# A change to a kernel

A Trainium2 kernel in Tile. Each change is traced through the code before it is run; then its result is given, and at the end why.

## The inputs

From the reference program:

~~~python
D_MODEL = 1024
BATCH = 1
SEQ = 2048
DEPTH = 1
GRID_W = 64
HEAD_DIM = 64
NA_HEADS = D_MODEL // 256
NA_WIDTH = NA_HEADS * HEAD_DIM
NA_KR_MAX = 8
NA_KC = 16
MLA_HEADS = D_MODEL // 128
MLA_NOPE = 64
MLA_ROPE = 32
MLA_V = 64
MLA_Q_RANK = 384
MLA_KV_RANK = 256
MLA_WIDTH = MLA_HEADS * MLA_V
ROPE_THETA = 10000.0
Q_BLOCK = 128
CONV_WIDTH = D_MODEL // 4
CONV_K = 3
D_MIX = NA_WIDTH + MLA_WIDTH + CONV_WIDTH
D_IN = 3 * NA_WIDTH + MLA_Q_RANK + MLA_KV_RANK + MLA_ROPE + 3 * CONV_WIDTH
OUT_GROUPS = D_MIX // HEAD_DIM
D_FF = -(-8 * D_MODEL // (3 * 256)) * 256
EPS = 1e-6
kernel_name = 'hybrid_na_mla_shortconv_encoder'
_drawn_inputs = setup_inputs
def setup_inputs(seed: int = 0) -> dict:
    key = jax.random.key(seed)
    ks = jax.random.split(key, 24)
    f32 = jnp.float32
    def dense(k, shape, fan_in, mult=1.0):
        return jax.random.normal(k, shape, f32) * (mult * fan_in ** -0.5)
    def gain(k, shape):
        return 1.0 + 0.05 * jax.random.normal(k, shape, f32)
    def small(k, shape, s):
        return s * jax.random.normal(k, shape, f32)
    L = DEPTH
    return {
        'x': jax.random.normal(ks[0], (BATCH, SEQ, D_MODEL), f32),
        'c': jax.random.normal(ks[1], (BATCH, D_MODEL), f32),
        'positions': jnp.broadcast_to(jnp.arange(SEQ, dtype=jnp.int32), (BATCH, SEQ)),
        'norm1_g': gain(ks[2], (L, D_MODEL)),
        'norm2_g': gain(ks[3], (L, D_MODEL)),
        'w_ada': dense(ks[4], (L, D_MODEL, 6 * D_MODEL), D_MODEL, 0.5),
        'b_ada': small(ks[5], (L, 6 * D_MODEL), 0.02),
        'w_in': dense(ks[6], (L, D_MODEL, D_IN), D_MODEL),
        'na_q_g': gain(ks[7], (L, HEAD_DIM)),
        'na_k_g': gain(ks[8], (L, HEAD_DIM)),
        'na_rpb': small(ks[9], (L, NA_HEADS, 2 * NA_KR_MAX - 1, 2 * NA_KC - 1), 0.05),
        'mla_q_a_g': gain(ks[10], (L, MLA_Q_RANK)),
        'mla_kv_a_g': gain(ks[11], (L, MLA_KV_RANK)),
        'mla_w_uq': dense(ks[12], (L, MLA_Q_RANK, MLA_HEADS * (MLA_NOPE + MLA_ROPE)), MLA_Q_RANK),
        'mla_w_ukv': dense(ks[13], (L, MLA_KV_RANK, MLA_HEADS * (MLA_NOPE + MLA_V)), MLA_KV_RANK),
        'mla_qn_g': gain(ks[14], (L, MLA_NOPE)),
        'mla_kn_g': gain(ks[15], (L, MLA_NOPE)),
        'mla_qr_g': gain(ks[16], (L, MLA_ROPE)),
        'mla_kr_g': gain(ks[17], (L, MLA_ROPE)),
        'conv_w': dense(ks[18], (L, CONV_K, CONV_WIDTH), CONV_K),
        'conv_b': small(ks[19], (L, CONV_WIDTH), 0.02),
        'out_norm_g': gain(ks[20], (L, D_MIX)),
        'w_out': dense(ks[21], (L, D_MIX, D_MODEL), D_MIX),
        'w_gu': dense(ks[22], (L, D_MODEL, 2 * D_FF), D_MODEL),
        'w_down': dense(ks[23], (L, D_FF, D_MODEL), D_FF),
    }
def setup_inputs(seed=0):
    import zlib
    import numpy as np
    out = dict(_drawn_inputs(seed))
    spreads = {}
    factors = {'norm1_g': 3.715,
     'norm2_g': 4.034,
     'na_q_g': 8.0,
     'na_k_g': 8.0,
     'na_rpb': 8.0,
     'mla_q_a_g': 8.0,
     'mla_kv_a_g': 5.076,
     'mla_qn_g': 8.0,
     'mla_kn_g': 8.0,
     'mla_qr_g': 8.0,
     'mla_kr_g': 8.0,
     'conv_b': 64.0,
     'out_norm_g': 4.079}
    for name, (base, spread) in spreads.items():
        noise = np.random.default_rng([zlib.crc32(name.encode()), seed]).standard_normal(out[name].shape)
        drawn = base * np.exp(spread * noise) if base else spread * noise
        out[name] = __import__('jax').numpy.asarray(drawn.astype(out[name].dtype))
    for name, factor in factors.items():
        out[name] = (out[name] * factor).astype(out[name].dtype)
    return out
~~~

## The kernel

This version passes the check below. Parts that the changes do not touch are left out, as marked.

~~~python
import math
from collections import deque
from contextlib import ExitStack
from functools import partial
import numpy as np
import concourse.bass as bass
import concourse.tile as tile
from concourse import mybir
from concourse.masks import make_identity
from concourse._compat import with_exitstack
F32 = mybir.dt.float32
F32R = mybir.dt.float32r
BF16 = mybir.dt.bfloat16
I32 = mybir.dt.int32
AF = mybir.ActivationFunctionType
ALU = mybir.AluOpType
AX = mybir.AxisListType
ET = mybir.EngineType
PSUM = bass.MemoryType.PSUM
DRAM = bass.MemoryType.DRAM
P = 128
T = 2048
D = 1024
KD = D // P
CH = 512
NCH = T // CH
NTT = CH // P
HD = 64
NAH = 4
MH = 8
NOPE = 64
ROPE = 32
QKD = NOPE + ROPE
QR = 384
KVR = 256
FF = 2816
NFF = FF // P
EPS = 1e-6
GW = 64
NEG = -1.0e30
MAGIC = 12582912.0
C_BADA = 0
C_C = 48
C_N1 = 56
C_N2 = 64
C_ON = 72
C_CB = 80
C_CW = 82
C_QA = 88
C_KVA = 91
C_NQ = 93
C_NK = 94
C_QN = 95
C_KN = 96
NCOL = 97
RWIN = [(0, 11), (4, 15), (12, 15), (20, 12)]
CWIN = [(0, 24), (8, 32), (24, 32), (40, 24)]
RCAT = [0, 1, 1, 2]
CCAT = [0, 1, 1, 2]
BCOL = {}
# ... lines 61 to 66 left out
NBC = _o
@with_exitstack
def encoder_trunk(ctx: ExitStack, tc: tile.TileContext, x, cols, pos, inv, rg, ind, sel, b_ada, w_ada, w_adat, crow, w_in, w_conv3,
# ... lines 70 to 72 left out
    dma = nc.sync.dma_start
    const = ctx.enter_context(tc.tile_pool(name="const", bufs=1))
    dram = ctx.enter_context(tc.tile_pool(name="dram", bufs=1, space=DRAM))
    def scratch(shape, name):
        return dram.tile(shape, F32, name=name)
# ... lines 78 to 85 left out
    nqh, nql = scratch([NAH * HD, T], "nqh"), scratch([NAH * HD, T], "nql")
    nkhd, nkld = scratch([NAH * HD, T], "nkhd"), scratch([NAH * HD, T], "nkld")
    nvt = scratch([T, NAH * HD], "nvt")
    ident = const.tile([P, P], F32, name="ident")
    make_identity(nc, ident)
    mh = const.tile([P, 16], F32, name="mh")
    g.memset(mh, -0.5)
    ones_f = const.tile([P, P], F32, name="ones_f")
    g.memset(ones_f, 1.0)
    ones_r = const.tile([P, 2], F32R, name="ones_r")
    g.memset(ones_r.bitcast(F32), 1.0)
    colt = const.tile([P, NCOL], F32, name="colt")
    dma(colt, cols)
    a1 = const.tile([P, KD], F32, name="a1")
    b1 = const.tile([P, KD], F32, name="b1")
    a2 = const.tile([P, KD], F32, name="a2")
    b2 = const.tile([P, KD], F32, name="b2")
    g1b = const.tile([P, D], F32, name="g1b")
    g2b = const.tile([P, D], F32, name="g2b")
    gnq = const.tile([P, 1], F32, name="gnq")
    v.tensor_scalar(gnq, colt[:, C_NQ:C_NQ + 1], HD ** -0.5, None, ALU.mult)
    cact = const.tile([P, KD], F32, name="cact")
    s.activation(cact, colt[:, C_C:C_C + KD], AF.Silu)
    def rstd(dst, ssq, n, inv_n):
        g.tensor_scalar(dst, ssq, inv_n, EPS, ALU.mult, ALU.add)
        g.tensor_tensor(out=dst, in0=dst, in1=mh[:, 0:1].broadcast_to([P, n]), op=ALU.pow)
    with ExitStack() as c1:
        mk = lambda name, bufs, **kw: c1.enter_context(tc.tile_pool(name=name, bufs=bufs, reuse_waits="tile", **kw))
# ... lines 114 to 128 left out
        def bank_mm():
            return banks["mm"].tile([P, CH], F32, name="mm")
        def bank_tp():
            return banks["tp"].tile([P, CH], F32, name="tp")
        def rstd_n(dst, ssq, n, inv_n):
            t = small.tile([P, 32], F32, name="nt")
            u = small.tile([P, 32], F32, name="nu")
            v.tensor_scalar(t[:, :n], ssq, inv_n, EPS, ALU.mult, ALU.add)
            s.activation(u[:, :n], t[:, :n], AF.Sqrt)
            v.reciprocal(u[:, :n], u[:, :n])
            w = small.tile([P, 32], F32, name="nw")
            v.tensor_tensor(out=w[:, :n], in0=u[:, :n], in1=u[:, :n], op=ALU.mult)
            v.scalar_tensor_tensor(w[:, :n], w[:, :n], -0.5, t[:, :n], ALU.mult, ALU.mult)
            v.scalar_tensor_tensor(dst, w[:, :n], 1.5, u[:, :n], ALU.add, ALU.mult)
        def ada_load(i, f, e):
            wt = ada.tile([P, D], F32, name="wt")
            r0 = (2 * i + e) * D + f * P
            dma(wt, w_adat[r0:r0 + P])
            return wt
        def ada_cols(i, f, wt, e, a_, b_, gcol):
            su = small.tile([P, 1], F32, name="su")
            v.scalar_tensor_tensor(wt, wt, 1.0, cb, ALU.mult, ALU.mult, accum_out=su)
            b0 = C_BADA + (3 * i + e) * KD + f
            if e == 0:
                v.tensor_tensor(out=b_[:, f:f + 1], in0=su, in1=colt[:, b0:b0 + 1], op=ALU.add)
            else:
                v.scalar_tensor_tensor(a_[:, f:f + 1], su, 1.0, colt[:, b0:b0 + 1], ALU.add, ALU.add)
                v.tensor_tensor(out=a_[:, f:f + 1], in0=a_[:, f:f + 1], in1=colt[:, gcol + f:gcol + f + 1], op=ALU.mult)
        def ada_rows(dst, c0, j):
            js = slice(j * CH, (j + 1) * CH)
            st = {}
            def load(k0):
                if k0 == 0:
                    dma(dst[:, js], b_ada[:, c0 + j * CH:c0 + (j + 1) * CH].broadcast_to([P, CH]))
                    st["acc"] = adacc.tile([P, CH], F32, name="acc")
                acc = st["acc"]
                wt = ada.tile([P, 2, CH], F32, name="wt")
# ... lines 166 to 172 left out
            def put():
                ps = bank_tp()
                pe.matmul(ps, ones_f, st["acc"], start=True, stop=True)
                v.tensor_tensor(out=dst[:, js], in0=dst[:, js], in1=ps, op=ALU.add)
            return [partial(load, k0) for k0 in range(0, KD, 2)] + [lambda: None, lambda: None, put]
        NT = T // P
        qta = tabs.tile([P, NT, ROPE], F32, name="qta")
        qtb = tabs.tile([P, NT, ROPE], F32, name="qtb")
        kta = tabs.tile([P, NT, ROPE], F32, name="kta")
        ktb = tabs.tile([P, NT, ROPE], F32, name="ktb")
        def rope_tables():
            neg = tm.tile([1, T], F32, name="neg", tag="qk")
            g.memset(neg, -1.0)
            dma(krh[ROPE:ROPE + 1, :], neg)
            posi = small.tile([P, NT], I32, name="posi", bufs=1)
            dma(posi, pos)
            posf = small.tile([P, NT], F32, name="posf", bufs=1)
            v.tensor_copy(posf, posi)
            invt = small.tile([P, 16], F32, name="invt", bufs=1)
            dma(invt, inv.broadcast_to([P, 16]))
            rgt = tm.tile([P, 2 * ROPE], F32, name="rgt", tag="qrr")
            dma(rgt, rg.broadcast_to([P, 2 * ROPE]))
            ang = tm.tile([P, NT, 16], F32, name="ang", tag="qn")
            v.tensor_tensor(out=ang, in0=posf[:, :, None].broadcast_to([P, NT, 16]),
                            in1=invt[:, None, :].broadcast_to([P, NT, 16]), op=ALU.mult)
            rn = tm.tile([P, NT, 16], F32, name="rn", tag="qrp")
# ... lines 199 to 207 left out
            sn = tm.tile([P, NT, 16], F32, name="sn", tag="qr2")
            cs = tm.tile([P, NT, 16], F32, name="cs", tag="kr2")
# ... lines 210 to 220 left out
        def split_w(raw, kk, n, eng=v):
            hi = wh.tile([P, 2, CH], F32R, name="whi")
            lo = wh.tile([P, 2, CH], F32R, name="wlo")
            s.activation(hi[:, :kk, :n], raw[:, :kk, :n], AF.Copy)
            eng.tensor_tensor(out=lo[:, :kk, :n], in0=raw[:, :kk, :n], in1=hi[:, :kk, :n].bitcast(F32),
                              op=ALU.subtract)
            return hi, lo
        def load_raw(parts):
            raw = wr.tile([P, 2, CH], F32, name="raw")
            for off, w, ap in parts:
                dma(raw[:, :ap.shape[0] // P, off:off + w], ap.rearrange("(k p) n -> p k n", p=P))
            return raw
        stream, loaded, split, taken = [], [], [], [0]
        def load_upto(n):
            while len(loaded) < min(n, len(stream)):
                loaded.append(load_raw(stream[len(loaded)][0]))
        def split_upto(n, eng=v):
            while len(split) < min(n, len(stream)):
                _, kk, w = stream[len(split)]
                split.append(split_w(loaded[len(split)], kk, w, eng))
        def weights_next():
            i = taken[0]
            taken[0] += 1
            load_upto(i + 5)
            split_upto(i + 3)
            return split[i]
        side, slow, ticks = deque(), deque(), [0]
        def tick():
            if side:
                side.popleft()()
            ticks[0] += 1
            if slow and ticks[0] % 2 == 0:
                slow.popleft()()
        def later(n):
            side.extend([lambda: None] * n)
        def tok_major(ps, hT, nk, n, k, hi, lo):
            first, last = k == 0, k == nk - 1
            th, tl = hT[k]
            def low(t):
                pe.matmul(ps[t][:, :n], tl[:, t * P:(t + 1) * P], hi, start=False, stop=last)
# ... lines 261 to 266 left out
            if not last:
                for t in range(NTT):
                    low(t)
        def steps(nk):
            ks = [0] + list(range(nk % 2 or 2, nk + 1, 2))
            return [(a, b - a) for a, b in zip(ks, ks[1:])]
        def proj(hT, nk, n, before=None):
            ps = [bank_mm() for _ in range(NTT)]
            for k0, kk in steps(nk):
                hi, lo = weights_next()
                for k in range(kk):
                    if before:
                        before(k0 + k)
                    tok_major(ps, hT, nk, n, k0 + k, hi[:, k, :n], lo[:, k, :n])
                    tick()
            return ps
        def transposes(src, w):
            tp = bank_tp()
            for t in range(NTT):
                pe.transpose(out=tp[:w, t * P:(t + 1) * P], in_=src(t), identity=ident)
            return tp
        def split_scaled(tp, hi, lo, gcol, w=P):
            s.activation(hi, tp, AF.Copy, scale=gcol)
            v.scalar_tensor_tensor(lo, tp, gcol, hi.bitcast(F32), ALU.mult, ALU.subtract)
        def cols_of(w, c0, n):
            return lambda k0, kk: [(0, n, w[k0 * P:(k0 + kk) * P, c0:c0 + n])]
        def load_x(c, t, xt):
            xx = xp.tile([P, D], F32, name="xx")
            dma(xx, x[c * CH + t * P:c * CH + (t + 1) * P, :])
            xt.append(xx)
        def stats_x(xt):
            ssx = small.tile([P, NTT], F32, name="ssx")
            for t in range(NTT):
                junk = junkp.tile([P, D], BF16, name="junk", tag="sq", bufs=2)
                s.activation(junk, xt[t], AF.Square, accum_out=ssx[:, t:t + 1])
            rx = small.tile([P, NTT], F32, name="rx")
            rstd_n(rx, ssx, NTT, 1.0 / D)
            return rx
        def scale_x(xt, rx, c0=0, c1=D):
            for t in range(NTT):
                v.tensor_scalar(xt[t][:, c0:c1], xt[t][:, c0:c1], rx[:, t:t + 1], None, ALU.mult)
        def flip_x(xt, f):
            return transposes(lambda t: xt[t][:, f * P:(f + 1) * P], P)
        def modulate(tp, hT, f, eng):
            th = hp.tile([P, CH], F32R, name="hh")
            tl = hp.tile([P, CH], F32R, name="hl")
            s.activation(th, tp, AF.Identity, scale=a1[:, f:f + 1], bias=b1[:, f:f + 1])
            hf = junkp.tile([P, CH], F32, name="hf", bufs=2)
            v.tensor_scalar(hf, tp, a1[:, f:f + 1], b1[:, f:f + 1], ALU.mult, ALU.add)
            eng.tensor_tensor(out=tl, in0=hf, in1=th.bitcast(F32), op=ALU.subtract)
            hT.append((th, tl))
        def p_cq(c, ps):
            cq = tm.tile([P, NTT, QR], F32, name="cq")
            ss = small.tile([P, NTT], F32, name="ssq")
            for t in range(NTT):
                junk = junkp.tile([P, D], BF16, name="junk", tag="sq", bufs=2)
                v.tensor_copy(cq[:, t], ps[t][:, :QR])
                s.activation(junk[:, :QR], cq[:, t], AF.Square, accum_out=ss[:, t:t + 1])
            rs = small.tile([P, NTT], F32, name="rsq")
            rstd_n(rs, ss, NTT, 1.0 / QR)
            for t in range(NTT):
                v.tensor_scalar(cq[:, t], cq[:, t], rs[:, t:t + 1], None, ALU.mult)
            return cq
        def t_cq(c, cq, cqT):
            def flip(k):
                tp = transposes(lambda t: cq[:, t, k * P:(k + 1) * P], P)
                th = latq.tile([P, CH], F32R, name="cqh")
                tl = latq.tile([P, CH], F32R, name="cql")
                split_scaled(tp, th, tl, colt[:, C_QA + k:C_QA + k + 1])
                cqT.append((th, tl))
            side.extend(partial(flip, k) for k in range(QR // P))
        NKV = KVR + ROPE
        def p_ckv(c, hT):
            ps = proj(hT, KD, NKV)
            ckv = tm.tile([P, NTT, NKV], F32, name="ckv")
            ss = small.tile([P, 2 * NTT], F32, name="ssk")
            for t in range(NTT):
                junk = junkp.tile([P, D], BF16, name="junk", tag="sq", bufs=2)
# ... lines 345 to 348 left out
            rs = small.tile([P, 2 * NTT], F32, name="rsk")
# ... lines 350 to 354 left out
            kr = tm.tile([P, NTT, ROPE], F32, name="kr")
            kr2 = tm.tile([P, NTT, ROPE], F32, name="kr2")
# ... lines 357 to 363 left out
        def t_ckv(c, a, ckvT):
            ckv, kr = a
            csl = slice(c * CH, (c + 1) * CH)
            def flip(k):
                tp = transposes(lambda t: ckv[:, t, k * P:(k + 1) * P], P)
                th = lat.tile([P, CH], F32R, name="ckh")
                tl = lat.tile([P, CH], F32R, name="ckl")
                split_scaled(tp, th, tl, colt[:, C_KVA + k:C_KVA + k + 1])
                ckvT.append((th, tl))
            def flip_r():
                tp = transposes(lambda t: kr[:, t], ROPE)
                eh = ev.tile([P, CH], F32R, name="eh")
                el = ev.tile([P, CH], F32R, name="el")
                s.activation(eh[:ROPE], tp[:ROPE], AF.Copy)
                v.tensor_tensor(out=el[:ROPE], in0=tp[:ROPE], in1=eh[:ROPE].bitcast(F32), op=ALU.subtract)
                dma(krh[:ROPE, csl], eh[:ROPE].bitcast(F32))
                dma(krl[:, csl], el[:ROPE].bitcast(F32))
            side.extend([partial(flip, 0), partial(flip, 1), flip_r])
        def heads_norm(ps):
            qk = tm.tile([P, NTT, CH], F32, name="qk")
            ss = small.tile([P, NTT, 8], F32, name="ssn")
            for t in range(NTT):
                s.activation(qk[:, t], ps[t], AF.Copy)
                sq = junkp.tile([P, CH], F32, name="sq", tag="sq", bufs=2)
                s.activation(sq, qk[:, t], AF.Square)
                v.reduce_sum(ss[:, t], sq.rearrange("p (h d) -> p h d", d=HD), axis=AX.X)
            rs = small.tile([P, NTT, 8], F32, name="rsn")
# ... lines 391 to 396 left out
        def p_nqk(c, hT):
            return heads_norm(proj(hT, KD, CH))
        def t_nqk(c, qk):
            csl = slice(c * CH, (c + 1) * CH)
            def flip(j):
                tp = transposes(lambda t: qk[:, t, j * P:(j + 1) * P], P)
                eh = ev.tile([P, CH], F32R, name="eh")
                el = ev.tile([P, CH], F32R, name="el")
                if j < 2:
                    tv = tp.rearrange("p (r a b) -> p a r b", a=4, b=16)
                    ehv = eh.rearrange("p (a r b) -> p a r b", a=4, b=16)
                    s.activation(ehv, tv, AF.Copy, scale=gnq)
                    tg = junkp.tile([P, CH], F32, name="hf", bufs=2)
                    v.tensor_scalar(tg.rearrange("p (a r b) -> p a r b", a=4, b=16), tv, gnq, None, ALU.mult)
                    g.tensor_tensor(out=el, in0=tg, in1=eh.bitcast(F32), op=ALU.subtract)
                else:
                    split_scaled(tp, eh, el, colt[:, C_NK:C_NK + 1])
                psl = slice((j % 2) * P, (j % 2 + 1) * P)
                dma((nqh if j < 2 else nkhd)[psl, csl], eh.bitcast(F32))
                dma((nql if j < 2 else nkld)[psl, csl], el.bitcast(F32))
            side.extend(partial(flip, j) for j in range(4))
        def p_nv(c, hT):
            csl = slice(c * CH, (c + 1) * CH)
            ps = proj(hT, KD, KVR)
            nv = tm.tile([P, NTT, KVR], F32, name="nv", tag="cq")
            for t in range(NTT):
                s.activation(nv[:, t], ps[t][:, :KVR], AF.Copy)
            dma(nvt[csl, :].rearrange("(t p) d -> p t d", p=P), nv)
        carry = {}
        def w_conv(j, k0):
            return [(0, 3 * P, w_conv3[k0 * P:(k0 + 2) * P, j * 3 * P:(j + 1) * 3 * P])]
        def feat_major(ps, hT, k, hi, lo):
            first, last = k == 0, k == KD - 1
            th, tl = hT[k]
            for i in range(3):
                sl = slice(i * P, (i + 1) * P)
                pe.matmul(ps[i], hi[:, sl], th, start=first, stop=False)
                pe.matmul(ps[i], lo[:, sl], th, start=False, stop=False)
                pe.matmul(ps[i], hi[:, sl], tl, start=False, stop=last)
        def p_conv(c, hT, j):
            ps = [bank_mm() for _ in range(3)]
            for k0 in range(0, KD, 2):
                hi, lo = weights_next()
                for k in range(2):
                    feat_major(ps, hT, k0 + k, hi[:, k], lo[:, k])
                    tick()
            conv(c, j, ps)
        def conv(c, j, ps):
            tok0 = c * CH
            ut = cv.tile([P, CH + 4], F32, name="ut")
            gb = cv.tile([P, CH + 2], F32, name="gb")
            cu = cv.tile([P, 4], F32, name=f"cu{j}")
# ... lines 449 to 454 left out
            gc = junkp.tile([P, CH], F32, name="hf", bufs=2)
# ... lines 456 to 466 left out
            y = cv.tile([P, CH + 2], F32, name="y")
# ... lines 468 to 474 left out
        def p_uq(c, cqT, grp):
            ps = proj(cqT, QR // P, QR)
            ss = small.tile([P, 2, NTT * 4], F32, name="ssu")
            qn = tm.tile([P, NTT, 4, NOPE], F32, name="qn")
            qrp = tm.tile([P, NTT, 4, ROPE], F32, name="qrp")
            for t in range(NTT):
# ... lines 481 to 483 left out
                sq = junkp.tile([P, CH], F32, name="sq", tag="sq", bufs=2)
# ... lines 485 to 490 left out
            rs = small.tile([P, 2, NTT * 4], F32, name="rsu")
            rstd_n(rs[:, 0], ss[:, 0], NTT * 4, 1.0 / NOPE)
            rstd_n(rs[:, 1], ss[:, 1], NTT * 4, 1.0 / ROPE)
            qrr = tm.tile([P, NTT, 4, ROPE], F32, name="qrr")
            qr2 = tm.tile([P, NTT, 4, ROPE], F32, name="qr2")
# ... lines 496 to 507 left out
        def t_uq(c, a, grp):
            qn, qrr = a
            csl = slice(c * CH, (c + 1) * CH)
            def flip(j):
                tp = transposes(lambda t: qn[:, t, 2 * j:2 * j + 2].rearrange("p h d -> p (h d)"), P)
                eh = ev.tile([P, CH], F32R, name="eh")
                el = ev.tile([P, CH], F32R, name="el")
                split_scaled(tp, eh, el, colt[:, C_QN:C_QN + 1])
                psl = slice((grp * 2 + j) * P, (grp * 2 + j + 1) * P)
                dma(qnh[psl, csl], eh.bitcast(F32))
                dma(qnl[psl, csl], el.bitcast(F32))
            def flip_r():
                tp = transposes(lambda t: qrr[:, t].rearrange("p h d -> p (h d)"), P)
                eh = ev.tile([P, CH], F32R, name="eh")
                el = ev.tile([P, CH], F32R, name="el")
                s.activation(eh, tp, AF.Copy)
                v.tensor_tensor(out=el, in0=tp, in1=eh.bitcast(F32), op=ALU.subtract)
                psl = slice(grp * P, (grp + 1) * P)
                dma(qrh[psl, csl], eh.bitcast(F32))
                dma(qrl[psl, csl], el.bitcast(F32))
            side.extend([partial(flip, 0), partial(flip, 1), flip_r])
        def p_kn(c, ckvT):
            return heads_norm(proj(ckvT, 2, CH))
        def t_kn(c, kn):
            csl = slice(c * CH, (c + 1) * CH)
            def flip(j):
                tp = transposes(lambda t: kn[:, t, j * P:(j + 1) * P], P)
                eh = ev.tile([P, CH], F32R, name="eh")
                el = ev.tile([P, CH], F32R, name="el")
                split_scaled(tp, eh, el, colt[:, C_KN:C_KN + 1])
                psl = slice(j * P, (j + 1) * P)
                dma(knh[psl, csl], eh.bitcast(F32))
                dma(knl[psl, csl], el.bitcast(F32))
            side.extend(partial(flip, j) for j in range(4))
        def p_v(c, ckvT):
            ps = proj(ckvT, 2, CH)
            for t in range(NTT):
                vt = ev.tile([P, MH, HD], F32, name="vt")
                s.activation(vt, ps[t].rearrange("p (h d) -> p h d", d=HD), AF.Copy)
                dma(vd[:, :, c * NTT + t, :], vt)
        def queue_w(parts, nk, n):
            for k0, kk in steps(nk):
                stream.append((parts(k0, kk), kk, n))
        w_cq = cols_of(w_in, 768, QR)
        for k0 in range(0, KD, 2):
            stream += [(w_cq(k0, 2), 2, QR), (w_conv(0, k0), 2, 3 * P)]
        for c in range(NCH):
# ... lines 555 to 562 left out
            for j in range(1 if c == 0 else 0, 2):
                queue_w(lambda k0, kk, j=j: w_conv(j, k0), KD, 3 * P)
            queue_w(cols_of(w_ukv, CH, CH), 2, CH)
        cb = adacc.tile([P, D], F32, name="cb")
        hT = []
        with ExitStack() as c0:
            for name, n in (("mm", 7), ("tp", 1)):
                banks[name] = c0.enter_context(tc.tile_pool(name=name + "0", bufs=n, reuse_waits="tile", space=PSUM))
            with tc.manual_schedule(engines={ET.PE, ET.Activation, ET.DVE, ET.Pool, ET.SP}):
                dma(cb, crow.broadcast_to([P, D]))
                xt = []
# ... lines 574 to 584 left out
                for f in range(KD):
                    k = f % 2
                    load_upto(f + 3)
                    for e, wt in enumerate(wts.pop(f)):
                        ada_cols(0, f, wt, e, a1, b1, C_N1)
                    if f + 2 < KD:
# ... lines 591 to 608 left out
        banks.update(mm=mk("pmm", 6, space=PSUM), tp=mk("ptp", 2, space=PSUM))
        rest = [lambda f=f, e=e: ada_cols(1, f, ada_load(1, f, e), e, a2, b2, C_N2)
                for f in range(KD) for e in range(2)]
        for d, c0 in ((g1b, 2 * D), (g2b, 5 * D)):
            for j in range(2):
                rest += ada_rows(d, c0, j)
        def flip_h(xt, hT, ahead):
            if len(hT) < min(KD, ahead):
                f = len(hT)
                modulate(flip_x(xt, f), hT, f, g if f % 2 else v)
        def drain():
            while side:
                tick()
        with tc.manual_schedule(engines={ET.PE, ET.SP}):
            for c in range(NCH):
                lastc = c == NCH - 1
                if c:
                    xt, hT = xn, hn
                    cq = p_cq(c, proj(hT, KD, QR, lambda k: flip_h(xt, hT, k + 3)))
                else:
                    rope_tables()
                drain()
                if not lastc:
                    xn, hn = [], []
                    slow.extendleft([lambda xn=xn: scale_x(xn, stats_x(xn))]
                                    + [partial(load_x, c + 1, t, xn) for t in reversed(range(NTT))])
                kv = p_ckv(c, hT)
# ... lines 636 to 656 left out
                if not lastc:
                    later(5 - len(side))
                    side.extend([partial(flip_h, xn, hn, KD)] * 5)
                p_conv(c, hT, 1)
# ... lines 661 to 663 left out
    SC = QKD ** -0.5
    c4 = ctx.enter_context(ExitStack())
    mk4 = lambda name, bufs, **kw: c4.enter_context(tc.tile_pool(name=name, bufs=bufs, reuse_waits="tile", **kw))
    with ExitStack() as c3:
        mk3 = lambda name, bufs, **kw: c3.enter_context(tc.tile_pool(name=name, bufs=bufs, reuse_waits="tile", **kw))
# ... lines 669 to 671 left out
        def load_head(h):
            hd = hds[h % 2]
            qh = hd.tile([QKD + 1, T], F32R, name="qh")
            ql = hd.tile([QKD, T], F32R, name="ql")
            kh = hd.tile([QKD + 1, T], F32R, name="kh")
            kl = hd.tile([QKD, T], F32R, name="kl")
            vt = hd.tile([P, T // P, HD], F32, name="vt")
            ns, rs = slice(h * NOPE, (h + 1) * NOPE), slice(h * ROPE, (h + 1) * ROPE)
            dma(qh[:NOPE].bitcast(F32), qnh[ns])
            dma(qh[NOPE:QKD].bitcast(F32), qrh[rs])
            dma(kh[:NOPE].bitcast(F32), knh[ns])
            dma(kh[NOPE:QKD + 1].bitcast(F32), krh)
            dma(ql[:NOPE].bitcast(F32), qnl[ns])
            dma(ql[NOPE:].bitcast(F32), qrl[rs])
            dma(kl[:NOPE].bitcast(F32), knl[ns])
            dma(kl[NOPE:QKD].bitcast(F32), krl)
            dma(vt, vd[:, h])
            heads[h] = (qh, ql, kh, kl, vt)
        pmx = mk3("pmx", 1, space=PSUM)
        def max_step(h, qc, j, mx):
            qh, _, kh = heads[h][:3]
            t, i = j // 2, j % 2
            qs = qh[:QKD, qc * CH + t * P:qc * CH + (t + 1) * P]
            ps = pmx.tile([P, 2, CH], F32, name="ps")
            for e in range(2):
                kc = (2 * i + e) * CH
                pe.matmul(ps[:, e], qs, kh[:QKD, kc:kc + CH], start=True, stop=True)
            v.reduce_max(mx[:, t, i:i + 1], ps.rearrange("p a b -> p (a b)"), axis=AX.X)
        def new_max():
            return mxp.tile([P, NTT, 2], F32, name="mx")
        mla = [(h, qc) for h in range(MH) for qc in range(NCH)]
        mxs = {}
        with ExitStack() as c2:
            mk = lambda name, bufs, **kw: c2.enter_context(tc.tile_pool(name=name, bufs=bufs, reuse_waits="tile", **kw))
            nkp = [mk("nka", 1)]
            nqp = mk("nqp", 1)
            nvp = mk("nvp", 2)
# ... lines 709 to 716 left out
            NKW = max(n for _, n in RWIN) * GW
            bias, nks, nqs, vts, ots = {}, {}, {}, {}, {}
            def load_rows(r):
                heads_of = lambda ap, c0, n: ap.rearrange("(h p) n -> p h n", p=HD)[:, :, c0:c0 + n]
                r0, n = RWIN[r][0] * GW, RWIN[r][1] * GW
                nk = nkp[r % 2].tile([P, 2, NAH, NKW], F32R, name="nk")
                nq = nqp.tile([P, NAH, CH], F32R, name="nq")
                for e in range(2):
                    ps = slice(e * HD, (e + 1) * HD)
                    for i, src in enumerate((nkhd, nkld)):
                        dma(nk[ps, i, :, :n].bitcast(F32), heads_of(src, r0, n))
                    dma(nq[ps].bitcast(F32), heads_of((nqh, nql)[e], r * CH, CH))
                nks[r], nqs[r] = nk, nq
            def load_unit(r, cg):
                r0, nr = RWIN[r]
                c0, wc = CWIN[cg]
                vt = nvp.tile([P, 4, NAH * HD], F32, name="nvt")
                rows = nvt.rearrange("(r q) d -> q r d", q=GW)[c0:c0 + wc]
                for e in range(4):
                    n = len(range(e, nr, 4))
                    dma(vt[e * wc:(e + 1) * wc, :n], rows[:, r0 + e:r0 + nr:4])
                vts[(r, cg)] = vt
                key = (RCAT[r], CCAT[cg])
                if key not in bias:
                    bo, bn = BCOL[key]
                    bt = nbp.tile([P, NAH, bn], F32, name=f"bt{CCAT[cg]}")
                    dma(bt, nbias[:, NAH * bo:NAH * (bo + bn)].rearrange("p (h n) -> p h n", h=NAH))
                    bias[key] = bt
            def scores(r, cg, h):
                r0, nr = RWIN[r]
                c0, wc = CWIN[cg]
                nkeys = nr * wc
                sp = pss.tile([P, CH], F32, name="sp")
                qs = nqs[r][:, h, cg * P:(cg + 1) * P]
                for i in range(2):
                    kw = nks[r][:, i, h].rearrange("p (r q) -> p r q", q=GW)[:, :nr, c0:c0 + wc]
                    pe.matmul(sp[:, :nkeys], qs, kw, start=i == 0, stop=i == 1)
                sb = nw.tile([P, 480], F32, name="sb")
                v.tensor_tensor(out=sb[:, :nkeys], in0=sp[:, :nkeys], in1=bias[(RCAT[r], CCAT[cg])][:, h], op=ALU.add)
                mx = nsm.tile([P, 1], F32, name="mx")
                v.tensor_reduce(mx, sb[:, :nkeys], axis=AX.X, op=ALU.max, negate=True)
                pr = nw.tile([P, 480], F32, name="pr")
                sm = nsm.tile([P, 1], F32, name="sm")
                s.activation(pr[:, :nkeys], sb[:, :nkeys], AF.Exp, bias=mx, accum_out=sm)
                ri = nsm.tile([P, 1], F32, name="ri")
                v.reciprocal(ri, sm)
                (g if h % 2 else v).tensor_scalar(pr[:, :nkeys], pr[:, :nkeys], ri, None, ALU.mult)
                return pr
            def kts(r, cg):
                nr, wc = RWIN[r][1], CWIN[cg][1]
                return [(i * wc, min(4, nr - i) * wc) for i in range(0, nr, 4)]
            def flip(r, cg, h, pr):
                kt = kts(r, cg)
                tp = pst.tile([P, CH], F32, name="tp")
                for j, (o, n) in enumerate(kt):
                    pe.transpose(out=tp[:n, j * P:(j + 1) * P], in_=pr[:, o:o + n], identity=ident)
                pt = nw.tile([P, 4, P], F32, name="pt")
                n0 = kt[0][1]
                nf = sum(1 for _, n in kt if n == n0)
                s.activation(pt[:n0, :nf], tp[:n0, :nf * P].rearrange("p (j q) -> p j q", q=P), AF.Copy)
                if nf < len(kt):
                    n = kt[-1][1]
                    s.activation(pt[:n, nf], tp[:n, nf * P:(nf + 1) * P], AF.Copy)
                return pt
            def values(r, cg, h, pt):
                kt = kts(r, cg)
                op = pso.tile([P, CH], F32, name="op")
                for j, (o, n) in enumerate(kt):
                    pe.matmul(op[:HD, :P], vts[(r, cg)][:n, j, h * HD:(h + 1) * HD], pt[:n, j], start=j == 0,
                              stop=j == len(kt) - 1)
                if cg == 0:
                    ots[h] = nop.tile([HD, CH], F32, name=f"ot{h}")
                s.activation(ots[h].rearrange("p (r q) -> p r q", q=GW)[:, :, cg * 16:(cg + 1) * 16],
                             op[:HD, :P].rearrange("p (r q) -> p r q", q=16), AF.Copy)
                if cg == 3:
                    dma(mixT[h * HD:(h + 1) * HD, r * CH:(r + 1) * CH], ots[h])
            with tc.high_priority():
                load_rows(0)
                load_unit(0, 0)
            units = [(r, cg, h) for r in range(4) for cg in range(4) for h in range(NAH)]
            prs, pts = {}, {}
            S1, S2 = 3, 5
            M0 = len(units) - 22
            for i in range(len(units) + S2):
                if M0 <= i < M0 + 16:
                    u, j = mla[(i - M0) // 8], (i - M0) % 8
                    if j == 0:
                        mxs[u] = new_max()
                    max_step(*u, j, mxs[u])
                if i < len(units):
                    r, cg, h = units[i]
                    if h == 0:
                        if cg == 1 and r + 1 < 4:
                            load_rows(r + 1)
                        if i:
                            load_unit(r, cg)
                        if (r, cg) == (2, 0):
                            load_head(0)
                    prs[i] = scores(*units[i])
                if 0 <= i - S1 < len(units):
                    pts[i - S1] = flip(*units[i - S1], prs.pop(i - S1))
                if 0 <= i - S2 < len(units):
                    values(*units[i - S2], pts.pop(i - S2))
        mk = mk3
# ... lines 821 to 834 left out
        def tmp(dt=F32):
            return t2.tile([P, CH], dt, name="t2")
        indr = sqp.tile([P, KD * 16], F32R, name="indr")
        selr = sqp.tile([48, KD * P], F32R, name="selr")
        rhl = sqp.tile([48, CH], F32R, name="rhl")
# ... lines 840 to 847 left out
        def dw_load(w, gb, row0, n, half, k0):
            hs = slice(half * CH, (half + 1) * CH)
            kk = min(2, n - k0)
            raw = dwr.tile([P, 2, CH], F32, name="draw")
            dma(raw[:, :kk], w[row0 + k0 * P:row0 + (k0 + kk) * P, hs].rearrange("(k p) n -> p k n", p=P))
            g.tensor_tensor(out=raw[:, :kk], in0=raw[:, :kk], in1=gb[:, None, hs].broadcast_to([P, kk, CH]),
                            op=ALU.mult)
            return raw, kk
        def mix_in(c, pool, bank, res, adders, per, bper):
            csl = slice(c * CH, (c + 1) * CH)
            mh_ = pool.tile([P, KD, CH], F32R, name="th")
            ml_ = pool.tile([P, KD, CH], F32R, name="tl")
            e2 = sqp.tile([16, CH], F32, name="e2")
            g.memset(e2, EPS)
            dma(e2[4:12], s2d[:, csl])
            lat = xnp.tile([P, NTT, CH], F32, name="xn")
            halves = lambda ap: ap.rearrange("(f p) n -> p f n", p=P)
            def load(f0):
                f1 = f0 + 2
                dma(mh_[:, f0:f1].bitcast(F32), halves(mixT[f0 * P:f1 * P, csl]))
                if 2 <= f0 < 6:
                    dma(lat[:, f0 - 2:f1 - 2], halves(mixU[(f0 - 2) * P:(f1 - 2) * P, csl]))
# ... lines 870 to 874 left out
            def stats():
                f, sqh, sql = sqs.pop(0)
                fs = slice(f * 16, (f + 1) * 16)
                pe.matmul(st[:16], indr[:, fs], sqh, start=f == order[0], stop=False)
                pe.matmul(st[:16], indr[:, fs], sql, start=False, stop=f == order[-1])
            for i, f in enumerate(order):
                raw = mh_[:, f].bitcast(F32)
                if 2 <= f < 6:
# ... lines 883 to 895 left out
                if i % per == per - 1:
                    yield
                    while len(sqs) > per:
                        stats()
            yield
# ... lines 901 to 903 left out
            v2 = tmp()
            v.scalar_tensor_tensor(v2[:16], st[:16], 1.0 / HD, e2, ALU.mult, ALU.add)
            s.activation(e2, v2[:16], AF.Ln)
            r2 = tmp()
# ... lines 908 to 927 left out
        NP = T // P // 2
        def gather_max(u):
            m4 = mxp.tile([P, NTT], F32, name="m4")
            v.reduce_max(m4, mxs.pop(u), axis=AX.X)
            return m4
        def put_max(u, m4):
            h, qc = u
            qh = heads[h][0]
            tp = pmi.tile([P, CH], F32, name="mi")
            pe.transpose(out=tp[:NTT, :P], in_=m4, identity=ident)
            mr = mxp.tile([NTT, P], F32R, name="mr")
            v.tensor_copy(mr, tp[:NTT, :P])
            dma(qh[QKD:QKD + 1, qc * CH:(qc + 1) * CH].bitcast(F32).rearrange("o (a b) -> o a b", a=NTT),
                mr.bitcast(F32))
        def pv(u, kp, tl):
            vt = heads[u[0]][4]
            for e in range(2):
                pe.matmul(tl["op"][e * HD:(e + 1) * HD], vt[:, 2 * kp + e], tl["p"][kp][:, e], start=kp == 0,
                          stop=kp == NP - 1, skip_group_check=True)
        def finish(u, tl):
            h, qc = u
            qsl = slice(qc * CH, (qc + 1) * CH)
            o = mo.tile([P, CH], F32, name="o", bufs=2)
            s.activation(o, tl["op"], AF.Copy)
            dma(mixT[256 + h * HD:256 + (h + 1) * HD, qsl], o[:HD])
            dma(mixU[h * HD:(h + 1) * HD, qsl], o[HD:])
        def sums(u, tl, stage):
            h, qc = u
            acc = tl["acc"]
            if u == mla[-1] and stage < 3:
                pass
            elif u == mla[-1] and stage == 3:
                tl["sp"] = pmi.tile([P, CH], F32, name="mi")
# ... lines 961 to 964 left out
            elif stage == 1:
                tl["ah"] = mo.tile([P, CH], F32R, name="ah")
                s.activation(tl["ah"], acc[:, 0], AF.Copy)
            elif stage == 2:
                tl["al"] = mo.tile([P, CH], F32R, name="al")
                g.tensor_tensor(out=tl["al"], in0=acc[:, 0], in1=tl["ah"].bitcast(F32), op=ALU.subtract)
            elif stage == 3:
                tl["sp"] = pmi.tile([P, CH], F32, name="mi")
                pe.matmul(tl["sp"][:1], ones_r[:, 0:1], tl["ah"], start=True, stop=False)
                pe.matmul(tl["sp"][:1], ones_r[:, 0:1], tl["al"], start=False, stop=True)
            else:
                s2 = ms.tile([1, CH], F32, name="s2")
                s.activation(s2, tl["sp"][:1], AF.Square, scale=math.sqrt(EPS))
                dma(s2d[h:h + 1, qc * CH:(qc + 1) * CH], s2)
        def score(u, kp):
            h, qc = u
            qh, ql, kh, kl, _ = heads[h]
            qsl = slice(qc * CH, (qc + 1) * CH)
            st = pst.tile([P, 2, CH], F32, name="st")
            for e in range(2):
                ks = slice((2 * kp + e) * P, (2 * kp + e + 1) * P)
                pe.matmul(st[:, e], kh[:, ks], qh[:, qsl], start=True, stop=False)
                pe.matmul(st[:, e], kh[:QKD, ks], ql[:, qsl], start=False, stop=False)
                pe.matmul(st[:, e], kl[:, ks], qh[:QKD, qsl], start=False, stop=True)
            return st
        def weights(u, kp, st, tl):
            p = pw.tile([P, 2, CH], F32, name="p32")
            s.activation(p, st, AF.Exp, scale=SC)
            tl["p"][kp] = p
        def add_sums(kp, tl):
            acc, p = tl["acc"], tl["p"]
            if kp:
                a = p[0] if kp == 1 else acc
                g.tensor_tensor(out=acc[:, 0], in0=a[:, 0], in1=p[kp][:, 0], op=ALU.add)
                v.tensor_tensor(out=acc[:, 1], in0=a[:, 1], in1=p[kp][:, 1], op=ALU.add)
# ... lines 1000 to 1005 left out
        with tc.manual_schedule(engines={ET.PE, ET.Activation, ET.DVE, ET.Pool}):
            for n in range(0, nslots + 6, 2):
# ... lines 1008 to 1012 left out
                if u:
                    h, qc = u
                    if kp == 0:
                        state[u] = dict(p={}, op=None, acc=acp.tile([P, 2, CH], F32, name="acc"))
# ... lines 1017 to 1028 left out
                if n and n - 2 < nslots:
                    pu, pk = mla[(n - 2) // NP], (n - 2) % NP
                    ptl = state[pu]
                    if pk == 0:
                        ptl["op"] = pso.tile([P, CH], F32, name="op")
# ... lines 1034 to 1053 left out
                if ui == len(mla) - 3 and kp == NP - 2:
                    mT = []
                    spare = pmx.tile([P, 2, CH], F32, name="ps")
# ... lines 1057 to 1065 left out
    mk = mk4
# ... lines 1067 to 1074 left out
    bank = lambda: pgu.tile([P, CH], F32, name="gu")
    def dw_prep(raw, kk):
        hi = wsp.tile([P, 2, CH], F32R, name="whi")
        lo = wsp.tile([P, 2, CH], F32R, name="wlo")
        s.activation(hi[:, :kk], raw[:, :kk], AF.Copy)
        v.tensor_tensor(out=lo[:, :kk], in0=raw[:, :kk], in1=hi[:, :kk].bitcast(F32), op=ALU.subtract)
        return hi, lo
    def gate_load(ff, u):
        raw = dwr.tile([P, KD, P], F32, name="draw")
        dma(raw, w_gu[:, u * FF + ff * P:u * FF + (ff + 1) * P].rearrange("(k p) n -> p k n", p=P))
        return (raw,)
    def gate_prep(raw):
        hi = wsp.tile([P, KD, P], F32R, name="whi")
        lo = wsp.tile([P, KD, P], F32R, name="wlo")
        s.activation(hi, raw, AF.Copy)
        v.tensor_tensor(out=lo, in0=raw, in1=hi.bitcast(F32), op=ALU.subtract)
        return hi, lo
    GS = 4
    groups = [(f0, min(GS, NFF - f0)) for f0 in range(0, NFF, GS)]
    stream, loaded, split = [], list(pre), []
    def rows_of(w, gb, row0, n):
        for half in range(2):
            for k0 in range(0, n, 2):
                stream.append((dw_load, dw_prep, (w, gb, row0, n, half, k0)))
    def early(c):
        return 1 <= c < NCH - 1
# ... lines 1101 to 1111 left out
    def weights_next():
        i = taken[0]
        taken[0] += 1
        while len(loaded) < min(i + 3, len(stream)):
            ld, _, args = stream[len(loaded)]
            loaded.append(ld(*args))
        while len(split) < min(i + 2, len(stream)):
            j = len(split)
            split.append(stream[j][1](*loaded[j]))
        return split[i]
    def step(side, n=1):
        for _ in range(n):
            next(side, None)
    def accumulate(lhs, x1, side, n_side=1, done=None):
        n = len(lhs)
        blocks = [(half, k0) for half in range(2) for k0 in range(0, n, 2)]
        for i, (half, k0) in enumerate(blocks):
            hs = slice(half * CH, (half + 1) * CH)
            if k0 == 0:
                ps = [pacc.tile([P, CH], F32, name="pa") for _ in range(NTT)]
# ... lines 1132 to 1149 left out
    def load_x1(c):
        x1 = []
        for t in range(NTT):
            xx = x1p[c % 2].tile([P, D], F32, name=f"x1_{t}")
            dma(xx, x[c * CH + t * P:c * CH + (t + 1) * P, :])
            x1.append(xx)
        return x1
    def norm2(x1, res):
        ss = small.tile([P, NTT, 2], F32, name="ss3")
# ... lines 1159 to 1161 left out
        s1 = small.tile([P, NTT], F32, name="s13")
        v.reduce_sum(s1, ss, axis=AX.X)
        rs = small.tile([P, NTT], F32, name="rs3")
        rstd(rs, s1, NTT, 1.0 / D)
        hh = tTa.tile([P, KD, CH], F32R, name="th")
        hl = tTa.tile([P, KD, CH], F32R, name="tl")
        xns = []
        for hf in range(2):
            xn = xnp.tile([P, NTT, CH], F32, name="xn")
# ... lines 1171 to 1188 left out
    def gate_up(h2, side):
        for u in range(2):
# ... lines 1191 to 1197 left out
            if u == 0:
                sg = sgp.tile([P, CH], F32, name="sg")
# ... lines 1200 to 1203 left out
        ah = actp.tile([P, CH], F32R, name="ah")
        al = actp.tile([P, CH], F32R, name="al")
# ... lines 1206 to 1209 left out
    with tc.manual_schedule(engines={ET.PE, ET.SP}):
        x1s, mTs, h2s = {}, {0: mT}, {c: [] for c in range(NCH)}
        def mix(c):
            mTs[c] = []
            return mix_in(c, tTb, bank, mTs[c], (v, g), 2, 2)
        def out_proj(c, side, n_side):
            x1s[c] = accumulate(mTs[c], lambda: load_x1(c), side, n_side)
            for _ in side:
                pass
        out_proj(0, mix(1), 1)
        out_proj(1, norm2(x1s[0], h2s[0]), 1)
        def store(c, half):
            hs = slice(half * CH, (half + 1) * CH)
            for t in range(NTT):
                dma(out[c * CH + t * P:c * CH + (t + 1) * P, hs], x1s[c][t][:, hs])
# ... lines 1225 to 1275 left out
def _group_table():
    t = np.zeros((P, KD, 16), np.float32)
    for f in range(KD):
        t[:HD, f, 2 * f] = 1.0
        t[HD:, f, 2 * f + 1] = 1.0
    return t
def _layout(i):
# ... lines 1283 to 1289 left out
    return {
# ... lines 1291 to 1296 left out
        "sel": np.tile(np.ascontiguousarray(_group_table().transpose(2, 1, 0)).reshape(16, KD * P), (3, 1)),
# ... lines 1298 to 1310 left out
def kernel(**inputs):
# ... lines 1312 to 1315 left out
    for name, a in _layout(inputs).items():
        a = np.ascontiguousarray(a)
        arrays[f"in_{name}"] = a
        args.append(nc.dram_tensor(f"in_{name}", a.shape, mybir.dt.from_np(a.dtype), kind="ExternalInput").ap())
    o = nc.dram_tensor("out_0", (T, D), F32, kind="ExternalOutput").ap()
# ... lines 1321 to 1325 left out
~~~

## The check

Each version is built for the chip and then run in the instruction-level simulator with its race detector on. The run must end, and the outputs must be finite and agree with the reference within bounds. A version can fail by a data race, a semaphore race, a deadlock, NaN or inf, wrong values, a read of memory that it has not written, or a refusal by the build. The simulator fills memory that was never written with NaN and refuses most reads of bytes that still belong to an earlier tile. Tile gives a tile its slot at its first write; tiles of one tag take their slots in the order in which the code first writes them, while other ready work may be reordered; a deadlock over slots is found when the kernel is built.

## Change 1, to the kernel above

~~~diff
--- before.py
+++ after.py
@@ -705,7 +705,7 @@
             mk = lambda name, bufs, **kw: c2.enter_context(tc.tile_pool(name=name, bufs=bufs, reuse_waits="tile", **kw))
             nkp = [mk("nka", 1)]
             nqp = mk("nqp", 1)
-            nvp = mk("nvp", 2)
+            nvp = mk("nvp", 3)
             nbp = mk("nbp", 1)
             nw = mk("nw", 3)
             nsm = mk("nsm", 6)
@@ -790,33 +790,34 @@
                              op[:HD, :P].rearrange("p (r q) -> p r q", q=16), AF.Copy)
                 if cg == 3:
                     dma(mixT[h * HD:(h + 1) * HD, r * CH:(r + 1) * CH], ots[h])
-            with tc.high_priority():
-                load_rows(0)
-                load_unit(0, 0)
             units = [(r, cg, h) for r in range(4) for cg in range(4) for h in range(NAH)]
             prs, pts = {}, {}
             S1, S2 = 3, 5
             M0 = len(units) - 22
-            for i in range(len(units) + S2):
-                if M0 <= i < M0 + 16:
-                    u, j = mla[(i - M0) // 8], (i - M0) % 8
-                    if j == 0:
-                        mxs[u] = new_max()
-                    max_step(*u, j, mxs[u])
-                if i < len(units):
-                    r, cg, h = units[i]
-                    if h == 0:
-                        if cg == 1 and r + 1 < 4:
+            with tc.manual_schedule(engines={ET.SP}):
+                with tc.high_priority():
+                    load_rows(0)
+                    load_unit(0, 0)
+                    load_unit(0, 1)
+                for i in range(len(units) + S2):
+                    if M0 <= i < M0 + 16:
+                        u, j = mla[(i - M0) // 8], (i - M0) % 8
+                        if j == 0:
+                            mxs[u] = new_max()
+                        max_step(*u, j, mxs[u])
+                    if i < len(units):
+                        r, cg, h = units[i]
+                        if h == 1 and i + 8 < len(units):
+                            load_unit(*units[i + 8][:2])
+                        if (cg, h) == (1, 0) and r + 1 < 4:
                             load_rows(r + 1)
-                        if i:
-                            load_unit(r, cg)
-                        if (r, cg) == (2, 0):
+                        if (r, cg, h) == (2, 0, 0):
                             load_head(0)
-                    prs[i] = scores(*units[i])
-                if 0 <= i - S1 < len(units):
-                    pts[i - S1] = flip(*units[i - S1], prs.pop(i - S1))
-                if 0 <= i - S2 < len(units):
-                    values(*units[i - S2], pts.pop(i - S2))
+                        prs[i] = scores(*units[i])
+                    if 0 <= i - S1 < len(units):
+                        pts[i - S1] = flip(*units[i - S1], prs.pop(i - S1))
+                    if 0 <= i - S2 < len(units):
+                        values(*units[i - S2], pts.pop(i - S2))
         mk = mk3
         hds.append(mk("hdb", 1, side="right"))
         tTa = mk4("tTa", 1)
~~~

### Trace

1. The diff, hunk by hunk.
- Hunk 1: pool `nvp` goes from 2 to 3 slots; tag `nvt`, tile [P, 4, 256] F32.
- Hunk 2a: the prologue and the unit loop move inside `tc.manual_schedule(engines={ET.SP})`; every `dma` there is `nc.sync.dma_start`, so the SP queue takes written order.
- Hunk 2b: the prologue gains `load_unit(0, 1)`.
- Hunk 2c: `load_unit(r, cg)` at h == 0 becomes `load_unit(*units[i + 8][:2])` at h == 1. It touches `vts`, tag `nvt`, the dict `bias`, and tags `bt0`, `bt1`, `bt2` in `nbp` (1 slot each).
- Hunk 2d: `load_rows(r + 1)` at (cg, h) == (1, 0) and `load_head(0)` at (2, 0, 0): same trips, rewritten conditions.

2. Is every unit loaded once, before its use? Number units U = 4r + cg, with i = 4U + h. The prologue loads U0 and U1. At i = 4U + 1, `units[i + 8]` is unit U + 2. So i = 1 loads U2, i = 5 loads U3, i = 9 loads U4 = (1,0), i = 25 loads U8 = (2,0), i = 53 loads U15 (61 < 64); i = 57 fails 65 < 64. Unit V is loaded at trip 4V − 7 and first scored at 4V, so `vts[(r, cg)]` and `bias[key]` exist in time.

3. Do three `nvt` slots suffice? `values(units[i - S2])` of unit V is written at trips 4V + 5 to 4V + 8. The load of unit V, at trip 4V − 7, takes the slot of unit V − 3, whose last `values` is at 4(V − 3) + 8 = 4V − 4. For V = 3: load written at i = 5, last reader of U0 written at i = 8. The load is thus written three trips before the releasing reader, and SP stalls on it. Does `values` of units[1..3] need a later SP instruction? It needs `pts`, `vts[(0,0)]`, `pso`, and `ots[h]`, a new tile when cg == 0. For U0 `vts[(0,0)]` and the `ots[h]` are first tiles, and `pts` and `pso` wait for nothing later on SP. For V = 7 (load at i = 21, release by `values` of U4 at i = 21..24) the new `ot{h}` may wait on the `mixT` stores of U3, written at i = 17..20, ahead of the load. This chain alone forms no cycle on SP, provided PE, ACT and DVE are free to reorder, and only SP is pinned. Growth is 4 KiB per partition, too small for a sum; several pools are left out.

4. The bias tiles. `key = (RCAT[r], CCAT[cg])`, tile name `bt{CCAT[cg]}`, `mk("nbp", 1)`. New keys appear at U0 (0,0) bt0, U1 (0,1) bt1, U3 (0,2) bt2, U4 (1,0) bt0, U5 (1,1) bt1, U7 (1,2) bt2, U12 (2,0) bt0, U13 (2,1) bt1, U15 (2,2) bt2. A new tile needs the last reader of the old tile of its tag, the `v.tensor_tensor(... in1=bias[...])` in `scores`.
- U4, bt0: load at i = 9; old readers are U0, i = 0..3. Clear.
- U5, bt1: load at i = 13; old readers U1, U2, up to i = 11. Clear.
- U7, bt2: load at i = 21; old readers U3, i = 12..15. Clear.
- U12, bt0: load at i = 41; key (1,0) read by U4 and U8, up to i = 35. Clear.
- U13, bt1: load at i = 45; key (1,1) read by U5, U6, U9, U10, up to i = 43. Clear.
- U15, bt2: load at i = 53; key (1,2) read by U7 and U11, up to i = 47. Clear.
No bias tile is replaced ahead of a reader that is written later.

5. `load_rows(r + 1)` at i = 16r + 4. `nqp = mk("nqp", 1)` gives tag `nq` one slot. `nkp[r % 2]` alternates; the second pool is in left-out lines. In `load_rows` the order is two `nk` DMAs, then `dma(nq[ps]...)`. The new `nq` for row r + 1 needs release of `nqs[r]`, read by `qs = nqs[r][:, h, cg * P:(cg + 1) * P]` in `scores` of all four units of row r, up to trip 16r + 15. In the passing version the scheduler could hold this DMA back and issue later-written SP work first. With SP pinned to written order, everything behind it on the queue waits until the last score matmul of row r completes.

6. Row 0 by hand. SP order: rows(0), unit U0, unit U1, unit U2 (i = 1), rows(1) (i = 4), unit U3 (i = 5), unit U4 (i = 9). The `nq` DMA of rows(1) waits for the matmuls of `scores` at i = 0..15, that is U0 to U3. What do the U3 matmuls, i = 12..15, need? Operands `nqs[0]` and `nks[0]` are loaded. They also need `sp = pss.tile(...)`, whose slot frees only after `v.tensor_tensor(out=sb, in0=sp, in1=bias[(0, 2)][:, h])`. The key (0,2) is tile `bt2`, first loaded in `load_unit(0, 3)` at i = 5, behind the `nq` DMA on SP. So no `sp` tile of U3 is released until `bt2` lands. The four matmul groups of U3 can all finish only if `pss` holds four `sp` tiles at once.

7. How many slots has `pss`? Its line is left out, in lines 709 to 716. The PSUM budget bounds it: the Trainium skill, "PSUM — Partial Sum Buffer", states eight banks of 2 KiB per partition. `pmx` holds [P, 2, CH] F32, two banks, leaving six for `pss`, `pst` and `pso`, each tile one bank. Four for `pss` would leave one each for `pst` and `pso`, so this route is not certain from the count alone.

8. A second route, independent of `pss`: tag `pt` in `nw` has 3 slots. U3's `values` need `vts[(0,3)]`, also behind the `nq` DMA, but U3's matmuls do not wait on them directly. Without `bt2`, U3 produces no `sb`, so the chain ends at `sp`; the number of `sp` slots is what counts in row 0. Row 1 gives the same: rows(2) at i = 20, U7's new `bt2` at i = 21. Row 2 has `bt2` of key (1,2) resident, so no cycle there. Step 8 therefore adds no independent route; with `pss` at three slots or fewer, the fourth `sp` waits on the add, the add on `bt2`, `bt2` on the `nq` DMA ahead of it, and that DMA on the fourth matmul group. That is a closed cycle.

9. Remaining places. `load_head(0)` at i = 32 takes the first tiles of `hds[0]`; `max_step` starts at M0 = 42 and reads `qh[:QKD]`, `kh[:QKD]` after it. `mixT` stores sit behind stalled loads but hold only `ot{h}`: U3's stores (i = 17..20) precede rows(2)'s block in time of need by U4's `values`; the store written at i = 20 follows rows(2) in that trip, and `values` of (1,0,3) needs `ot3`, so `pt`, `pr`, `sb`, `sp` back up and row 1's scores cannot finish if `ot3` has one slot. No operand, dtype or engine changes.

10. Weighing. Unit coverage, `nvt` and the bias tags close. The pinned SP order puts the single-slot `nq` reload ahead of `bt2`, which row 0's last scores need to free `sp`; a further cycle runs through the `ot3` store in row 1. Escape needs four `pss` slots and spare `ot` slots together. The cycle holds on every schedule and is over slots, so the build should report a deadlock before any run.

Verdict before the run: it deadlocks (chance of passing: 7 in 100).

### Result

The version deadlocked.

~~~text
DeadlockException: Deadlock detected!
Tile nq_6654 (needed by I-6657, InstDMACopy from kernel.py::728) is waiting for a slot of tag 'nq' (without tag= or offset=, a tile's tag is its name) of pool 'nqp' (bufs=1); all of that tag's slots are held by nq_6568.
Tile sp_6931 (needed by I-6932, InstMatmult from kernel.py::753) is waiting for a slot of tag 'sp' (without tag= or offset=, a tile's tag is its name) of pool 'pss' (bufs=2); all of that tag's slots are held by sp_6874, sp_6906.
If the tiles on a line above must be live at the same time, raise bufs= for their tag or give some of them another tag.
  line 1322, in kernel: with tile.TileContext(nc, schedule_with_timeline_sim=True) as tc:
~~~

## Trying a fix

Steps 5 and 6 found this fault: nq_6654 is row 1's reload, nq_6568 row 0's tile, sp_6931 a score tile. The message's bufs=2 for 'pss' settles step 7's open count. Loading each row at its own first unit also puts the stores of step 9 in order.

~~~diff
--- before.py
+++ after.py
@@ -810,6 +810,6 @@
                         if h == 1 and i + 8 < len(units):
                             load_unit(*units[i + 8][:2])
-                        if (cg, h) == (1, 0) and r + 1 < 4:
-                            load_rows(r + 1)
+                        if (cg, h) == (0, 0) and r:
+                            load_rows(r)
                         if (r, cg, h) == (2, 0, 0):
                             load_head(0)
~~~

Row r is now loaded at i = 16r, behind its predecessor's biases, values and the `ot` stores two rows back. The old `nq` readers, ending at 16r - 1, need nothing later on SP. Unit loads still run two units ahead, and their three-slot waits point to values that need only earlier SP work. No tile grows. Left-out pool lines and a later fault hidden by the early build stop remain the risks. Chance of passing: 86 in 100.

The patched version passed the check.

The run confirms that the build now orders the instructions and that the outputs pass; it was not on a chip. It does not test `ot` apart from `nq`. The patch cures the fault and keeps the unit loads two units ahead in written order. It gives up the early load of keys: both `nk` DMAs of each half move with `nq`, though only `nq` had to move, provided that the second pool of `nkp`, whose line is left out, has a slot of its own. Splitting them would be another place to mend.

## Why change 1 failed

With `tc.manual_schedule(engines={ET.SP})` a DMA of the SP queue that waits for a slot blocks every DMA written after it on that queue in the region. So no reader that must free that slot may depend on a later DMA of the queue. Before the change SP was not pinned, and `load_unit` could be issued ahead of the blocked `nq` DMA. The build stops while the instructions are being ordered, so no program exists and nothing reaches a chip.

The trace in hindsight. Step 6 decided it, and the message settles the `pss` count that step 7 left open, which closes the cycle at the end of step 8. Step 10's "Escape needs four `pss` slots and spare `ot` slots together" is false in its second half. The `ot3` wait of steps 9 and 10 is not reported, and by the code it closes no cycle of its own. Even with one slot each for `op` and `tp`, a held `ot3` leaves `op` with units[19], `pt` with 20 to 22, `tp` with 23, `pr` with 24 to 26, `sb` with 27 to 29 and the two `sp` slots with 30 and 31. With U7's `bt2`, which is part of the `nq` cycle, set aside, the `ot3` wait by itself therefore lets row 1's last score matmul, at trip 31, run. Step 9's claim that row 1's scores cannot finish if `ot3` has one slot, and step 10's "further cycle", are false; the verdict stands on the `nq` cycle alone. The patched version fits that verdict, but moving the row load also moves it behind the `ot` stores, so it does not test `ot` apart from `nq`.

To carry over. When a change pins a DMA queue to written order, take each load that reuses a slot of its tag, whether the tag has one slot or several, and check that no use of the tile that held the slot needs anything written later on that queue, including loads that only free a PSUM slot.
